# A change to a kernel

A Trainium2 kernel in Tile. Each change is traced through the code before it is run; then its result is given, and at the end why.

## The inputs

From the reference program:

~~~python
D_MODEL = 1024
BATCH = 1
SEQ = 512
DEPTH = 1
DEC_BATCH = 1
DEC_SEQ = 512
PAST_LEN = 128
PLE_DIM = 256
M_HEADS = 4
M_QK = 128
M_V = 256
M_CHUNK = 64
M_CONV = 5
A_HEADS = 8
A_NOPE = 128
A_ROPE = 64
A_V = 128
Q_LORA = 256
KV_LORA = 256
ROPE_THETA = 10000.0
Q_BLOCK = 128
D_FF = -(-(8 * D_MODEL) // (3 * 256)) * 256
EPS = 1e-6
M_QK_W = 2 * M_HEADS * M_QK
M_V_W = M_HEADS * M_V
M_GATE_W = 4 * M_HEADS
MERGE_W = 2 * D_MODEL
IN_SIZES = (M_QK_W, M_V_W, M_V_W, M_GATE_W, Q_LORA, KV_LORA, A_ROPE, MERGE_W)
IN_W = M_QK_W + 2 * M_V_W + M_GATE_W + Q_LORA + KV_LORA + A_ROPE + MERGE_W
kernel_name = "hybrid_mlstm_mla_encoder"
_drawn_inputs = setup_inputs
def setup_inputs(seed: int = 0) -> dict:
    key = jax.random.key(seed)
    ks = jax.random.split(key, 32)
    def nrm(k, shape, scale):
        return jax.random.normal(k, shape, jnp.float32) * scale
    def gain(k, shape):
        return 1.0 + 0.05 * jax.random.normal(k, shape, jnp.float32)
    i_bias = nrm(ks[10], (DEPTH, 2 * M_HEADS), 0.1)
    f_bias = 3.0 + nrm(ks[11], (DEPTH, 2 * M_HEADS), 0.5)
    return {
        "x_prompt": nrm(ks[0], (BATCH, SEQ, D_MODEL), 1.0),
        "x_sample": nrm(ks[1], (DEC_BATCH, DEC_SEQ, D_MODEL), 1.0),
        "p_prompt": nrm(ks[2], (DEPTH, BATCH, SEQ, PLE_DIM), 1.0),
        "p_sample": nrm(ks[3], (DEPTH, DEC_BATCH, DEC_SEQ, PLE_DIM), 1.0),
        "g_mix": gain(ks[4], (DEPTH, D_MODEL)),
        "w_in": nrm(ks[5], (DEPTH, D_MODEL, IN_W), D_MODEL ** -0.5),
        "b_gate": jnp.concatenate([i_bias, f_bias], axis=-1),
        "conv_w": nrm(ks[6], (DEPTH, M_CONV, M_QK_W), M_CONV ** -0.5),
        "g_mhead": gain(ks[7], (DEPTH, M_V_W)),
        "w_mo": nrm(ks[8], (DEPTH, M_V_W, D_MODEL), M_V_W ** -0.5),
        "g_q": gain(ks[9], (DEPTH, Q_LORA)),
        "w_uq": nrm(ks[12], (DEPTH, Q_LORA, A_HEADS * (A_NOPE + A_ROPE)), Q_LORA ** -0.5),
        "g_kv": gain(ks[13], (DEPTH, KV_LORA)),
        "w_ukv": nrm(ks[14], (DEPTH, KV_LORA, A_HEADS * (A_NOPE + A_V)), KV_LORA ** -0.5),
        "w_ao": nrm(ks[15], (DEPTH, A_HEADS * A_V, D_MODEL), (A_HEADS * A_V) ** -0.5),
        "w_out": nrm(ks[16], (DEPTH, D_MODEL, D_MODEL), D_MODEL ** -0.5),
        "g_ffn": gain(ks[17], (DEPTH, D_MODEL)),
        "w_gate": nrm(ks[18], (DEPTH, D_MODEL, D_FF), D_MODEL ** -0.5),
        "w_up": nrm(ks[19], (DEPTH, D_MODEL, D_FF), D_MODEL ** -0.5),
        "w_down": nrm(ks[20], (DEPTH, D_FF, D_MODEL), D_FF ** -0.5),
        "w_ple": nrm(ks[21], (DEPTH, PLE_DIM, D_MODEL), PLE_DIM ** -0.5),
        "w_ple_gate": nrm(ks[22], (DEPTH, D_MODEL, D_MODEL), D_MODEL ** -0.5),
        "g_final": gain(ks[23], (D_MODEL,)),
    }
def setup_inputs(seed=0):
    import zlib
    import numpy as np
    out = dict(_drawn_inputs(seed))
    spreads = {}
    factors = {'g_mhead': 17.293, 'g_q': 8.0, 'g_kv': 8.0, 'g_ffn': 6.006}
    for name, (base, spread) in spreads.items():
        noise = np.random.default_rng([zlib.crc32(name.encode()), seed]).standard_normal(out[name].shape)
        drawn = base * np.exp(spread * noise) if base else spread * noise
        out[name] = __import__('jax').numpy.asarray(drawn.astype(out[name].dtype))
    for name, factor in factors.items():
        out[name] = (out[name] * factor).astype(out[name].dtype)
    return out
~~~

## The kernel

This version passes the check below. Parts that the changes do not touch are left out, as marked.

~~~python
from contextlib import ExitStack
import concourse.bass as bass
import concourse.tile as tile
from concourse import mybir
from concourse._compat import with_exitstack
F32 = mybir.dt.float32
F32R = mybir.dt.float32r
I32 = mybir.dt.int32
AF = mybir.ActivationFunctionType
ALU = mybir.AluOpType
PSUM = bass.MemoryType.PSUM
DRAM = bass.MemoryType.DRAM
P = 128
T = 512
NB = T // P
G = 2
D = 1024
KD = D // P
# ... lines 19 to 23 left out
NEG = -1.0e30
# ... lines 25 to 30 left out
NCOL = 80
W8 = {}
for _n in ["gate"]:
    W8[_n] = 0
for _h in range(MH):
    for _i, _n in enumerate(["q", "k", "v0", "v1", "o0", "o1"]):
        W8[f"{_n}{_h}" if len(_n) == 1 else f"{_n[0]}{2 * _h + int(_n[1])}"] = 1 + 6 * _h + _i
for _i in range(2):
    W8[f"cq{_i}"] = 25 + _i
    W8[f"ckv{_i}"] = 27 + _i
for _i in range(8):
    W8[f"gm{_i}"] = 29 + _i
    W8[f"ga{_i}"] = 37 + _i
    W8[f"mo{_i}"] = 45 + _i
    W8[f"ao{_i}"] = 53 + _i
    W8[f"out{_i}"] = 61 + _i
    W8[f"pg{_i}"] = 69 + _i
for _i in range(NF):
    W8[f"fg{_i}"] = 77 + _i
    W8[f"fu{_i}"] = 77 + NF + _i
NW8 = 77 + 2 * NF
FWD_OFF = [0, 4, 7, 9]
BWD_OFF = [0, 1, 3, 6]
@with_exitstack
def encoder_kernel(ctx: ExitStack, tc: tile.TileContext, a):
    nc = tc.nc
    pinned = [False]
    class Engine:
        def __init__(self, e):
# ... lines 60 to 72 stand in the diff
    ids = [0]
    def nm(s):
        ids[0] += 1
        return f"{s}_{ids[0]}"
    class Slots:
        def __init__(self, name, side=None, **bufs):
            self.ctx = ExitStack()
            self.pool = self.ctx.enter_context(tc.tile_pool(name=name, bufs=1, side=side, reuse_waits="tile"))
# ... lines 81 to 85 left out
    WP = Slots("WP", wst=2, whi=2, wlo=2)
    EV = Slots("EV", ch=2, bk=2)
# ... lines 88 to 94 left out
            t = self.tags[n]
            return self.pool.tile([P, T], F32, name=nm(n), tag=t, bufs=self.bufs[t])
    pb = [None]
    def banks(name, bufs, **tags):
        if pb[0]:
            pb[0].ctx.close()
        pb[0] = Banks(name, bufs, tags) if name else None
    def bank(n="mm"):
# ... lines 103 to 109 stand in the diff
        return cols[:, o : o + 1]
    one = cp.tile([P, 1], F32, name="one")
    GP.memset(one, 1.0)
    onesr = cp.tile([P, P], F32R, name="onesr")
    GP.tensor_copy(out=onesr, in_=one.to_broadcast([P, P]))
    ones = onesr.bitcast(F32)
    rcol = [cp.tile([P, 2 * NB], F32, name=f"rcol{g}") for g in range(G)]
    hg = cp.tile([P, 8], F32, name="hg")
    V.tensor_scalar(out=hg, in0=cols[:, 24:32], scalar1=0.5, scalar2=None, op0=ALU.mult)
    def lo_of(out, src, hi, e=V):
        e.tensor_tensor(out=out, in0=src, in1=hi.bitcast(F32), op=ALU.subtract)
    def split(src, sl, tag, n, e=V):
        hi = sl(tag, n + "h", F32R)
        S.copy(hi, src)
        lo = sl(tag, n + "l", F32R)
        lo_of(lo, src, hi, e)
        return hi, lo
# ... lines 127 to 133 stand in the diff
        lo_of(lo[:, :n], st[:, :n], hi[:, :n])
        return hi, lo
    last_mm = [None]
    def proj1(w, x, nk=KD, off=0, bn="mm", tok=slice(0, T), mid=None):
        whi, wlo = w
        bk = bank(bn)[:, tok]
        for k in range(nk):
            c = slice(off + k * P, off + (k + 1) * P)
            if mid and k == nk - 3:
                mid()
            hi, lo = (v[:, tok] for v in x[k])
            E.matmul(bk, whi[:, c], hi, start=k == 0, stop=False)
            E.matmul(bk, whi[:, c], lo, start=False, stop=False)
            last_mm[0] = E.matmul(bk, wlo[:, c], hi, start=False, stop=k == nk - 1)
        return bk
    def w8(name):
        return weight(a["w8"][W8[name]])
    def rsqrt(src, n, scale):
# ... lines 152 to 155 left out
        V.tensor_scalar(out=v, in0=src, scalar1=scale, scalar2=EPS, op0=ALU.mult, op1=ALU.add)
        sh = tl("ri", I32)
        V.tensor_scalar(out=sh, in0=v.bitcast(I32), scalar1=1, scalar2=None, op0=ALU.logical_shift_right)
        y0 = tl("ry", I32) if w == 8 else sh
        V.tensor_scalar(out=y0, in0=sh, scalar1=-1, scalar2=MAGIC, op0=ALU.mult, op1=ALU.add)
        y = y0.bitcast(F32)
        t = tl("rt")
        V.tensor_tensor(out=t, in0=y, in1=y, op=ALU.mult)
        V.tensor_tensor(out=t, in0=t, in1=v, op=ALU.mult)
        t2 = tl("ru")
        V.scalar_tensor_tensor(out=t2, in0=t, scalar=-10.0 / 3, in1=t, op0=ALU.add, op1=ALU.mult)
        y1 = tl("rx") if w == 8 else y
        V.scalar_tensor_tensor(out=y1, in0=t2, scalar=5.0, in1=y, op0=ALU.add, op1=ALU.mult)
        t = tl("rt")
        V.tensor_tensor(out=t, in0=y1, in1=y1, op=ALU.mult)
        V.scalar_tensor_tensor(out=t, in0=t, scalar=-27.0 / 1024, in1=v, op0=ALU.mult, op1=ALU.mult)
        y2 = tl("rw") if w == 8 else t2
        V.scalar_tensor_tensor(out=y2, in0=t, scalar=0.5625, in1=y1, op0=ALU.add, op1=ALU.mult)
# ... lines 174 to 181 left out
    def spread(r, diag, b0=0, nb=NB):
        rh = sm.tile([P, 8], F32R, name=nm("rh"), tag="rh", bufs=2)[:, 0 : 2 * nb]
        V.tensor_copy(out=rh, in_=r)
        rl = sm.tile([P, 8], F32, name=nm("rl"), tag="rl", bufs=2)[:, 0 : 2 * nb]
        V.tensor_tensor(out=rl, in0=r, in1=rh.bitcast(F32), op=ALU.subtract)
        bc = bank("rbc")[:, b0 * P : (b0 + nb) * P]
        for i, v in enumerate((rh.bitcast(F32), rl)):
            dg = diag()[:, 0 : nb * P]
            V.tensor_tensor(
                out=dg.rearrange("p (a b) -> p a b", a=nb),
                in0=ident[:, None, :].to_broadcast([P, nb, P]),
# ... lines 193 to 197 left out
    def spread_f32(r, b0=0, nb=NB, bn="rbc"):
        bc = bank(bn)
        for i in range(nb):
            E.matmul(
                bc[:, (b0 + i) * P : (b0 + i + 1) * P], r[:, 2 * i : 2 * i + 1].to_broadcast([P, P]), ident,
# ... lines 203 to 215 left out
        def add(self, src, keep=False, tok=slice(0, T)):
            q = self.sl(self.tag, "sq")
            S.activation(out=q[:, tok], in_=src[:, tok], func=AF.Square)
            if self.sq and not keep:
                V.tensor_tensor(out=self.sq[0][:, tok], in0=self.sq[0][:, tok], in1=q[:, tok], op=ALU.add)
            else:
                self.sq.append(q)
        def rstd_bank(self, n, b0=0, nb=NB):
            return rstd_bank(self.sq, n, self.sl, None, b0, nb)
    def gsplit(src, gcol, sl, tag, n):
        hi = sl(tag, n + "h", F32R)
        S.activation(out=hi, in_=src, func=AF.Copy, scale=gcol)
        lo = sl(tag, n + "l", F32R)
        V.scalar_tensor_tensor(out=lo, in0=src, scalar=gcol, in1=hi.bitcast(F32), op0=ALU.mult, op1=ALU.subtract)
        return hi, lo
    LAT = Slots("LAT", "right", raw=8)
    H = Slots("H", h=32, rs=2)
    MC = Slots("MC", sel=2)
    X0 = Slots("X0", x=16, raw=2, tr=15)
    R = Slots("R", "right", r=12, tr=2)
    h, rs1 = [], []
    xs = [[X0("x", "x") for _ in range(KD)] for _ in range(G)]
    def split_x(g):
        h.append([gsplit(xs[g][k], col("g_mix", k), H, "h", "h") for k in range(KD)])
    def norm_x(g):
        q = xs[g]
        for k in range(KD):
            if k in (2, 5):
                GP.tensor_tensor(out=q[k], in0=q[k], in1=q[k], op=ALU.mult)
            else:
                S.activation(out=q[k], in_=q[k], func=AF.Square)
        for i, j, e in ((2, 5, GP), (0, 1, V), (3, 4, GP), (6, 7, V), (0, 3, V), (2, 6, V), (0, 2, V)):
            e.tensor_tensor(out=q[i], in0=q[i], in1=q[j], op=ALU.add)
        t = H("rs", "rs1")
# ... lines 250 to 259 stand in the diff
        return t
    early = {}
    split_x(0)
# ... lines 263 to 269 stand in the diff
    early["cq0", 1] = raw(proj1(wq, h[1]))
    norm_x(0)
    norm_x(1)
    def hproj(w, g, out, bk=None):
        V.tensor_tensor(out=out, in0=rs1[g], in1=proj1(w, h[g]) if bk is None else bk, op=ALU.mult)
        return out
    gsd = [dr.tile([64, T], F32, name=f"gsd{g}") for g in range(G)]
    rid = [dr.tile([16, T], F32, name=f"rid{i}") for i in range(2)]
    lfd = dr.tile([16, T], F32, name="lfd")
    for g in range(G):
        s = EV("ch", "gsb")
        V.tensor_tensor(out=s, in0=early["gate", g], in1=rs1[g], op=ALU.mult)
        S.activation(out=s, in_=s, func=AF.Identity, bias=col("b_gate"))
# ... lines 283 to 290 stand in the diff
            early[n, g] = raw(proj1(w, h[g]))
    X0.close()
    nmr = MC.pool.tile([P, T], F32R, name="nmr")
    mcols = [MC.pool.tile([P, 5, NB, 2, 4], F32, name=f"mcols{g}") for g in range(G)]
    identr = MC.pool.tile([P, P], F32R, name="identr")
    V.tensor_copy(out=identr, in_=ident)
    aug = MC.pool.tile([P, 2, NB, 2], F32, name="aug")
# ... lines 298 to 308 stand in the diff
    def row(n):
        return R("r", n)[0:64]
# ... lines 311 to 317 stand in the diff
    V.reciprocal(out=z, in_=z)
    V.tensor_tensor(out=z, in0=u, in1=z, op=ALU.mult)
    V.tensor_tensor(out=u, in0=z, in1=z, op=ALU.mult)
    V.tensor_scalar(out=q, in0=u, scalar1=1.0 / 17, scalar2=None, op0=ALU.mult)
    for n in (15, 13, 11, 9, 7, 5, 3):
        V.scalar_tensor_tensor(out=q, in0=q, scalar=1.0 / n, in1=u, op0=ALU.add, op1=ALU.mult)
# ... lines 324 to 336 stand in the diff
    ri = row("ri")
    rf = row("rf")
    flip(rf, rf_n)
    flip(ri, ri_n)
    b = row("b")
    rmask = row("rm")
    GP.memset(rmask, 1.0)
    GP.memset(rmask.rearrange("p (a b) -> p a b", a=NB)[:, :, 0:1], 0.0)
    V.tensor_tensor_scan(out=b, data0=rmask, data1=rf, initial=0.0, op0=ALU.mult, op1=ALU.add)
    A = [row(f"A{d}") for d in range(NB)]
    V.tensor_tensor(out=A[0], in0=ri, in1=b, op=ALU.subtract)
    M = row("M")
    mprev = sm.tile([64, 4], F32, name="mprev")
    GP.memset(mprev, 0.0)
# ... lines 351 to 358 left out
    for d in range(1, NB):
        GP.tensor_copy(out=A[d][:, (NB - d) * P : T], in_=A[0][:, (NB - d) * P : T])
# ... lines 361 to 370 left out
    V.tensor_tensor(out=em, in0=b, in1=M, op=ALU.add)
    S.activation(out=em, in_=em, func=AF.Exp, scale=-1.0)
    V.tensor_scalar(out=M, in0=M, scalar1=-1.0, scalar2=None, op0=ALU.mult)
# ... lines 374 to 376 left out
    V.tensor_tensor(out=nmr[64:128], in0=Mn, in1=nmr[0:64].bitcast(F32), op=ALU.subtract)
    for d in range(NB + 1):
        src = A[d] if d < NB else em
        fl = row("fl")
        flip(fl, src)
        tp = bank("tpc")
        for j in range(NB):
            E.transpose(tp[:, j * 64 : (j + 1) * 64], fl[:, j * P : (j + 1) * P], ident[0:64, 0:64])
        t4 = tp[:, 0 : NB * 64].rearrange("p (a d x) -> p a d x", a=NB, d=2)
        for g in range(G):
            V.tensor_copy(out=mcols[g][:, d], in_=t4[:, :, :, 4 * g : 4 * g + 4])
    M1 = Slots("M1", qk=8, tr=4, to=4, va=4, S=8)
    R.close()
    M2 = Slots("M2", w=1, ph=2, pl=2, hm=2)
    hzd = [[dr.tile([P, T], F32, name=f"hzd{g}_{c}") for c in range(8)] for g in range(G)]
    mst = [None] * MH
    def mlstm_proj(hd):
        qk = [[None, None] for _ in range(G)]
        for qi, nme in enumerate(["q", "k"]):
            w = w8(f"{nme}{hd}")
            ch = 4 * qi + hd
            for g in range(G):
# ... lines 399 to 401 left out
                S.activation(out=acc, in_=bk, func=AF.Copy, scale=cw[2])
# ... lines 403 to 408 left out
                S.activation(out=bk, in_=acc, func=AF.Tanh, scale=0.5)
# ... lines 410 to 412 left out
        wv = [w8(f"v{2 * hd + c}") for c in range(2)]
        for g in range(G):
            v2 = [M1("va", "va", F32R, (P, NB, 258)) for _ in range(2)]
            for i in range(2):
                GP.tensor_copy(out=v2[i][:, :, 256:258], in_=aug[:, i])
            bks = [bank(), bank()]
            for i in range(NB):
                out = bks[i // 2][:, 256 * (i % 2) : 256 * (i % 2) + 256]
                tb = slice(i * P, (i + 1) * P)
                for k in range(KD):
                    whi, wlo = wv[k // 4]
                    n = slice(256 * (k % 4), 256 * (k % 4) + 256)
                    hi, lo = h[g][k]
                    E.matmul(out, hi[:, tb], whi[:, n], start=k == 0, stop=False)
                    E.matmul(out, lo[:, tb], whi[:, n], start=False, stop=False)
                    E.matmul(out, hi[:, tb], wlo[:, n], start=False, stop=k == KD - 1)
            for i in range(NB):
# ... lines 430 to 432 left out
                S.activation(out=hi_, in_=src, func=AF.Copy, scale=sc)
                V.scalar_tensor_tensor(
                    out=lo_, in0=src, scalar=sc, in1=hi_.bitcast(F32), op0=ALU.mult, op1=ALU.subtract
# ... lines 436 to 438 left out
        for g in range(G):
            (qh, ql), (kh, kl) = qk[g]
            st = []
            for j in range(NB):
# ... lines 443 to 447 left out
                s = M1("S", "st")
                S.activation(out=s, in_=bk, func=AF.Copy, scale=0.25 * P**-0.5)
                st.append(s)
            sts.append(st)
        to = [[None] * 2 for _ in range(G)]
        for c in range(2):
            w = w8(f"o{2 * hd + c}")
# ... lines 455 to 460 stand in the diff
        st = sts[g]
        hm = M2("hm", "hm", F32, (P, NB, 256))
        ssq = sm.tile([P, NB], F32, name=nm("ssm"), tag="ssm", bufs=2)
        dn = sm.tile([P, 2 * NB], F32, name=nm("dn"), tag="dn", bufs=2)
        rc = sm.tile([P, 2 * NB], F32, name=nm("rc"), tag="rc", bufs=2)
        for d in range(2):
            sel = MC("sel", "sel", F32R, (P, P))
            rw = 32 * d + 4 * g + hd
            GP.tensor_copy(out=sel, in_=esel[:, rw : rw + 1].to_broadcast([P, P]))
# ... lines 470 to 481 left out
            for j in range(NB):
                blocks = range(j, NB) if d == 0 else range(0, j + 1)
                for n, i in enumerate(blocks):
                    src = b1 if i == j else b0
                    S.activation(
# ... lines 487 to 489 left out
                        bias=mcols[g][:, abs(i - j), j, d, hd : hd + 1],
                    )
                lo_i, hi_i = blocks[0], blocks[-1] + 1
                cc = slice(offs[j] * P, (offs[j] + len(blocks)) * P)
                V.tensor_tensor(out=w[:, cc], in0=w[:, cc], in1=st[j][:, lo_i * P : hi_i * P], op=ALU.mult)
            S.copy(phi, w)
            lo_of(plo, w, phi)
            for i in range(NB):
# ... lines 498 to 515 left out
                if d == 0:
                    S.activation(out=hm[:, i, :], in_=bk[:, 0:256], func=AF.Copy, scale=rc[:, e : e + 1])
# ... lines 518 to 520 left out
                        op0=ALU.mult, op1=ALU.add,
                    )
                    S.activation(out=bk[:, 0:256], in_=hm[:, i, :], func=AF.Square, accum_out=ssq[:, i : i + 1])
        rs = rsqrt(ssq, NB, 1.0 / 256)
        for i in range(NB):
            V.tensor_scalar(out=hm[:, i, :], in0=hm[:, i, :], scalar1=rs[:, i : i + 1], scalar2=None, op0=ALU.mult)
        for c in range(2):
            tp = bank("ht")
# ... lines 529 to 536 stand in the diff
        for j, (n, gn, g) in enumerate(pairs):
            sq = [M1("tr", "sq") for _ in range(2)]
            for i in range(2):
                S.activation(out=sq[i], in_=early[f"{n}{i}", g], func=AF.Square)
            GP.tensor_tensor(out=sq[0], in0=sq[0], in1=sq[1], op=ALU.add)
            sumsq(pc[:, 8 * j : 8 * j + 8], sq[:1])
        ro = sm.tile([P, 32], F32, name="ro")
        for j, (n, gn, g) in enumerate(pairs):
# ... lines 545 to 556 left out
    for hd in range(MH):
        for g in range(G):
            if (hd, g) == LATN:
                lat_norms()
            mlstm_chain(hd, g)
        if hd < MH - 1:
            mlstm_proj(hd + 1)
    tmd = [[dr.tile([P, T], F32, name=f"tmd{g}_{c}") for c in range(KD)] for g in range(G)]
    tad = [[dr.tile([P, T], F32, name=f"tad{g}_{c}") for c in range(KD)] for g in range(G)]
    def merge_gate(name, dst, c):
        w = w8(f"{name}{c}")
# ... lines 568 to 574 stand in the diff
    M2.close()
    M1.close()
    MC.close()
    banks("P2", dict(mm=2, pj=1, sc=2, tp=2, av=1), mm="mm", pj="pj", sc="sc", tp="pt", av="av")
    Q = Slots("Q", tr=3, qkv=12, qst=4, p=3, ph=1, pl=1)
    QL = Slots("QL", lat=16)
    lat = {}
    for n in ("ckv", "cq"):
        lat[n] = [[split(early[f"{n}{i}", g], QL, "lat", n) for i in range(2)] for g in range(G)]
    LAT.close()
    WX = Slots("WX", "right", wst=2, s3=2, wp=1)
    vd = [[dr.tile([NB, P, T], F32, name=f"vd{g}{i}") for i in range(2)] for g in range(G)]
    for half in range(2):
        whi, wlo = weight(a["wv"][half])
        for g in range(G):
            for i in range(NB):
                bk = bank()
                for k in range(2):
                    n = slice(T * k, T * k + T)
                    hi, lo = (x[:, i * P : (i + 1) * P] for x in lat["ckv"][g][k])
                    E.matmul(bk, hi, whi[:, n], start=k == 0, stop=False)
                    E.matmul(bk, lo, whi[:, n], start=False, stop=False)
# ... lines 597 to 608 stand in the diff
        V.tensor_tensor(out=r[0:n], in0=src[0:n], in1=cos[0:n], op=ALU.mult)
        s = Q("tr", "rs")
        for i in range(nblk):
            o = i ^ 1
            V.tensor_tensor(
                out=s[32 * o : 32 * o + 32], in0=src[32 * i : 32 * i + 32], in1=sin[32 * i : 32 * i + 32], op=ALU.mult
            )
        V.tensor_tensor(out=r[0:n], in0=r[0:n], in1=s[0:n], op=ALU.add)
        return r
# ... lines 618 to 624 stand in the diff
        for o in (0, 64):
            S.copy(kh[o : o + 64], r[0:64])
        for o in (0, 64):
            V.tensor_tensor(out=kl[o : o + 64], in0=r[0:64], in1=kh[0:64].bitcast(F32), op=ALU.subtract)
        kst.append((kh, kl))
    scale = (128 + 64) ** -0.5
    qst = [[None] * 2 for _ in range(G)]
    def attn_proj(hd, g, wa):
        if hd % 2 == 0:
            r = rope(proj1(wa, lat["cq"][g], 2, 0, "pj"), 4)
            st0 = Q("qst", "qs0", F32R)
            st1 = Q("qst", "qs1", F32R)
            S.copy(st0[0:64], r[0:64])
            S.copy(st1[64:128], r[64:128])
            V.tensor_tensor(out=st0[64:128], in0=r[0:64], in1=st0[0:64].bitcast(F32), op=ALU.subtract)
            V.tensor_tensor(out=st1[0:64], in0=r[64:128], in1=st1[64:128].bitcast(F32), op=ALU.subtract)
            qst[g] = [st0, st1]
        qn = split(proj1(wa, lat["cq"][g], 2, 256, "pj"), Q, "qkv", "qn")
# ... lines 643 to 649 stand in the diff
        (qh, ql), (nh, nl), (vh, vl), q2 = ops
        kh, kl = kst[g]
        ph = Q("ph", "aph", F32R, (P, NB, T))
        pl = Q("pl", "apl", F32R, (P, NB, T))
        for i in range(NB):
            c = slice(i * P, (i + 1) * P)
            bk = bank("sc")
            E.matmul(bk, qh[:, c], nh, start=True, stop=False)
# ... lines 658 to 663 left out
            V.tensor_scalar(out=mx[:, 1:2], in0=mx[:, 0:1], scalar1=-scale, scalar2=None, op0=ALU.mult)
            p = Q("p", "p")
            S.activation(out=p, in_=bk, func=AF.Exp, bias=mx[:, 1:2], scale=scale, accum_out=mx[:, 2:3])
            V.reciprocal(out=mx[:, 3:4], in_=mx[:, 2:3])
            if i != 1:
                S.activation(out=p, in_=p, func=AF.Copy, scale=mx[:, 3:4])
            else:
                V.tensor_scalar(out=p, in0=p, scalar1=mx[:, 3:4], scalar2=None, op0=ALU.mult)
            tp = bank("pt")
            for j in range(NB):
                E.transpose(tp[:, j * P : (j + 1) * P], p[:, j * P : (j + 1) * P], ident)
            tp3 = tp.rearrange("p (a b) -> p a b", a=NB)
            S.copy(ph[:, :, c], tp3)
            lo_of(pl[:, :, c], tp3, ph[:, :, c])
        ob = bank("av")
        for j in range(NB):
            c = slice(j * P, (j + 1) * P)
            E.matmul(ob, vh[:, c], ph[:, j], start=j == 0, stop=False)
            E.matmul(ob, vl[:, c], ph[:, j], start=False, stop=False)
# ... lines 683 to 692 stand in the diff
    def op(name, n, dt):
        return (H if name in ("P1", "P2", "P7", "P6") else late["OP"])("h", n, dt)
    class Ops:
        def __init__(self, raw, tmp, sums):
            self.raw, self.tmp, self.sums = raw, tmp, sums
            self.r, self.t, self.x = {}, {}, {}
        def get(self, n, k):
            if (n, k) not in self.r:
                self.r[n, k] = self.raw({"a": 0, "b": 1, "c": 0, "d": 1}[n], k + 4 * (n in "cd"))
            return self.r[n, k]
        def part(self, name, k):
            if name in ("P1", "P2", "P3"):
# ... lines 705 to 711 stand in the diff
                add(out=t, in0=t, in1=self.get("a", k), op=ALU.subtract)
# ... lines 713 to 721 stand in the diff
            for k in ks:
                if len(x) == k:
                    src = self.part(name, k)
                    hi = op(name, "xh", F32R)
                    S.copy(hi, src)
                    lo = op(name, "xl", F32R)
                    lo_of(lo, src, hi)
                    x.append((hi, lo))
# ... lines 730 to 734 left out
    def wsplit(src):
        n, t = src.shape[-1], wpair()
        hi, lo = t[:, 0:n], t[:, n : 2 * n]
        S.copy(hi, src)
        lo_of(lo, src, hi)
        return hi, lo
    class Seven:
        def __init__(self, srcs, kh, ops, out):
            n = kh * P
# ... lines 744 to 753 stand in the diff
                src = a11
            elif name == "P2":
                src = a12
            elif name == "P7":
                src = WX("s3", "s3")[:, :n]
                GP.tensor_tensor(out=src, in0=a11, in1=a21, op=ALU.add)
                GP.tensor_tensor(out=a21, in0=a21, in1=a22, op=ALU.add)
            elif name == "P6":
                GP.tensor_tensor(out=a11, in0=a11, in1=a21, op=ALU.add)
                src = a11
            elif name == "P5":
                src = a21
            elif name == "Q4":
                src = a22
            else:
                GP.tensor_tensor(out=a12, in0=a12, in1=a11, op=ALU.add)
                src = a12
            return wsplit(src)
        def product(self, name):
            whi, wlo = self.weights(name)
            b, first = {"P1": ("b1", 1), "P6": ("b1", 0), "P5": ("b1", 0), "P3": ("b1", 0), "P2": ("b0", 1),
                        "P7": ("b2", 1), "Q4": ("b2", 0)}[name]
            if first:
                self.bk[b] = bank(b)
            bk = self.bk[b]
            sk = dict(skip_group_check=True)
            for k in range(self.kh):
                c = slice(k * P, (k + 1) * P)
                hi, lo = self.ops.x[name][k]
# ... lines 783 to 788 stand in the diff
        if head:
            order = [(0, "P1"), (0, "P2"), (1, "P1"), (1, "P2"), (0, "P7"), (0, "P6"), (0, "P5"), (0, "Q4"), (1, "P7"), (0, "P3")]
        for i in range(1 if head else 0, len(quads)):
            for n in ("P6", "+P1", "P5", "+P2", "Q4", "+P7", "P3"):
                if n[0] != "+":
                    order.append((i, n))
# ... lines 795 to 807 stand in the diff
            if name in ("P1", "P6", "P5"):
                t = late["OP"]("ev", "u")
                S.copy(t, bk["b1"])
                keep[name] = t
            if name in ("P2", "P5", "Q4"):
                t = keep[{"P2": "P1", "P5": "P5", "Q4": "P6"}[name]]
                b = bk["b0" if name == "P2" else "b2"]
                V.tensor_tensor(out=t, in0=b, in1=t, op=ALU.add if name == "P2" else ALU.subtract)
                put({"P2": (0, 0), "P5": (1, 1), "Q4": (1, 0)}[name], t)
            if name == "P3":
                put((0, 1), bk["b1"])
        return out
    evn = [0]
    def ev4(n):
        evn[0] += 1
# ... lines 823 to 836 stand in the diff
        merge_gate(*bulk.pop(0))
    for hd in range(AH):
        if hd < AH - 1:
            wa = weight(a["wa"][hd + 1])
# ... lines 841 to 852 stand in the diff
    Q.close()
    late["OP"] = Slots("OP", h=24, sg=4, ev=8)
    z1d = [[dr.tile([P, T], F32, name=f"z1d{g}_{c}") for c in range(KD)] for g in range(G)]
    yr = [[None] * KD for _ in range(G)]
    banks("PF", dict(b0=2, b1=3, b2=2, sp=1), b0="b0", b1="b1", b2="b2", sp="sp")
    def put_z(c):
        def put(at, t):
# ... lines 860 to 866 stand in the diff
            cc, g = c + 4 * at[0], at[1]
            z = load4(z1d[g][cc])
            y = load(tad[g][cc], late["OP"] if c == 0 else X2, "sg" if c == 0 else "x")
            V.scalar_tensor_tensor(out=y, in0=y, scalar=1.0, in1=t, op0=ALU.add, op1=ALU.mult)
            V.tensor_tensor(out=y, in0=y, in1=z, op=ALU.add)
            yr[g][cc] = y
        return put
    oops = Ops(lambda g, k: load(ozd[g][k], X2, "x"), lambda: late["OP"]("ev", "t"), lambda n: V if n == "P7" else GP)
    def pair(kind, c, ops, put):
        return ops, lambda: Seven([a["w8"][W8[f"{kind}{i}"]] for i in (c, c + 4)], 4, ops, outputs(put))
    chain([pair("mo", c, hops, put_z(c)) for c in range(4)] + [pair("ao", c, oops, put_y(c)) for c in range(4)])
    y = [[None] * KD for _ in range(G)]
    for g in range(G):
        for k in (0, 4, 1, 5, 2, 6, 3, 7):
            t = yr[g][k]
            hi = H("h", "yh", F32R)
            S.activation(out=hi, in_=t, func=AF.Copy, scale=0.5)
            lo = H("h", "yl", F32R)
            V.scalar_tensor_tensor(out=lo, in0=t, scalar=0.5, in1=hi.bitcast(F32), op0=ALU.mult, op1=ALU.subtract)
            y[g][k] = (hi, lo)
    OP = late["OP"]
    banks("P3", dict(mm=5, tp=1, bc=2), mm="mm", tp="ssc", bc="rbc")
# ... lines 889 to 902 left out
        V.scalar_tensor_tensor(out=t, in0=x2[g][k], scalar=col("g_ffn", k), in1=rs2[g], op0=ALU.mult, op1=ALU.mult)
        return t
    h2 = Ops(hn, lambda: OP("ev", "t"), lambda n: GP if n == "Q4" else V)
    def spread2(g):
        rs2[g] = spread_f32(r2[g])
    def out_proj(g, c, mid=None):
        bk = proj1(w8(f"out{c}"), y[g], mid=mid)
        x = load(a[f"x{g}"][c], X2, "x", "x2")
        V.tensor_tensor(out=x, in0=x, in1=bk, op=ALU.add)
# ... lines 912 to 915 left out
    pp, wple = [], []
    for c in range(KD):
        pinned[0] = c == KD - 1
        out_proj(1, c, {0: lambda: sums(0), 1: lambda: spread2(0)}.get(c))
        if c == 0:
            inv(0)
        if 2 <= c < 6:
            h2.need("P1", [c - 2])
            h2.need("P2", [c - 2])
        if c == 3:
            pp = [[split(load(a[f"p{g}"][k], OP, "ev"), OP, "h", "pl") for k in range(2)] for g in range(G)]
# ... lines 927 to 933 stand in the diff
    todo = [(c, g) for c in range(KD) for g in range(G)]
# ... lines 935 to 946 stand in the diff
    inv(1)
    emb(1)
    spread2(1)
    emb(2)
    for k in range(4):
        h2.get("b", k)
        h2.get("d", k)
        emb(1)
        h2.need("P7", [k])
        emb(1)
    emb(len(todo))
    pinned[0] = False
    for n in ("P6", "P3", "P5", "Q4"):
        h2.need(n)
    banks("PF", dict(b0=2, b1=3, b2=2, sp=1), b0="b0", b1="b1", b2="b2", sp="sp")
    actd = {}
    sgn = [0]
    def sg_tile():
        sl_, tag = ((H, "rs"), (OP, "sg"), (EV, "ch"), (OP, "sg"), (EV, "bk"))[sgn[0] % 5]
        sgn[0] += 1
        return sl_(tag, "sg")
    def gate_up(f1, f2):
        sg, ac = {}, {}
        def gate(at, t):
            sg[at] = sg_tile()
            S.activation(out=sg[at], in_=t, func=AF.Silu)
        def up(at, t):
            e = V if at == (0, 1) else GP
            e.tensor_tensor(out=sg[at], in0=sg[at], in1=t, op=ALU.mult)
            ac[at] = sg[at]
            if len(ac) == 4:
                a_, b_, c_, d_ = (ac[x] for x in ((0, 0), (0, 1), (1, 0), (1, 1)))
                t1, t3, t2, t4 = (OP("ev", "t") for _ in range(4))
                GP.tensor_tensor(out=t1, in0=a_, in1=b_, op=ALU.subtract)
                GP.tensor_tensor(out=t3, in0=b_, in1=d_, op=ALU.subtract)
                GP.tensor_tensor(out=t2, in0=t3, in1=a_, op=ALU.subtract)
# ... lines 983 to 989 stand in the diff
    class Loaded:
        def __init__(self, f0, nk):
            self.f0, self.nk, self.x = f0, nk, {}
        def need(self, name):
            if name not in self.x:
                self.x[name] = []
                for j in range(self.nk):
                    src = load(actd[self.f0 + j, name], OP, "ev")
                    hi = op(name, "xh", F32R)
                    S.copy(hi, src)
                    lo = op(name, "xl", F32R)
                    lo_of(lo, src, hi)
                    self.x[name].append((hi, lo))
    def add_to(c1, c2):
        def put(to, b, op=ALU.add):
            V.tensor_tensor(out=to, in0=to, in1=b, op=op)
        def out(name, bk):
            if name == "P1":
                put(x2[0][c1], bk["b1"])
            elif name == "P2":
                put(x2[0][c1], bk["b0"])
            elif name == "P6":
                put(x2[0][c2], bk["b1"], ALU.subtract)
            elif name == "P5":
                put(x2[1][c2], bk["b1"], ALU.subtract)
                put(x2[1][c2], bk["b2"])
            elif name == "Q4":
                put(x2[0][c2], bk["b2"])
            elif name == "P3":
# ... lines 1019 to 1026 left out
    quads, f0 = [], 0
    for nf in FF_PARTS:
        for j in range(nf // 2):
            quads += gate_up(f0 + j, f0 + j + nf // 2)
        f0 += nf
    f0 = 0
    for pi, nf in enumerate(FF_PARTS):
        quads += down(pi, f0, nf // 2)
        f0 += nf
    chain(quads, head=True)
    banks("P4", dict(mm=5, tp=1, bc=2), mm="mm", tp="ssc", bc="rbc")
    x3 = [[None] * KD for _ in range(G)]
    for c in range(KD):
        for g in range(G):
            x3[g][c] = split(x2[g][c], H, "h", "x")
# ... lines 1042 to 1048 stand in the diff
        for k in range(KD):
            if mid and k == 4:
                mid()
            whi, wlo = ws[k // 4]
            c = slice(k % 4 * P, k % 4 * P + P)
            hi, lo = (v[:, tok] for v in x[k])
            E.matmul(bk, whi[:, c], hi, start=k == 0, stop=False)
            E.matmul(bk, whi[:, c], lo, start=False, stop=False)
            E.matmul(bk, wlo[:, c], hi, start=False, stop=k == KD - 1)
        return bk
    def embed(c, g, bk, tok=slice(0, T), bp=None, keep=False):
        bp = load(emd[g][c], OP, "ev") if bp is None else bp
        t, x = sl("h", "pt")[:, tok], x2[g][c][:, tok]
        S.activation(out=t, in_=bk, func=AF.Tanh, scale=0.5)
        V.scalar_tensor_tensor(out=t, in0=t, scalar=1.0, in1=bp[:, tok], op0=ALU.add, op1=ALU.mult)
        V.scalar_tensor_tensor(out=x, in0=t, scalar=0.5, in1=x, op0=ALU.mult, op1=ALU.add)
        ss[g].add(x2[g][c], keep, tok)
    def finish(g, cs, b0=0, nb=NB):
        tok, n = slice(b0 * P, (b0 + nb) * P), nb * P
        per = T // n
        for c0 in range(cs[0], cs[-1] + 1, per):
            ob = sl("h", "o")
            for i in range(per):
                c = c0 + i
                V.scalar_tensor_tensor(
# ... lines 1074 to 1080 stand in the diff
    def spread3(g, b0=0, nb=NB):
        rs2[g] = spread_f32(r2[g], b0, nb)
    for c in range(LEAD):
        w = halves(c)
        for g in range(G):
            embed(c, g, proj2(w, x3[g]))
    for c in range(LEAD, KD):
        embed(c, 0, proj2(halves(c), x3[0]))
    w = halves(LEAD)
    pinned[0] = True
# ... lines 1091 to 1093 left out
        bk = proj2(w, x3[1], mid=(lambda: sums(0)) if s == 0 else (lambda: spread3(0)) if s == 1 else None)
# ... lines 1095 to 1103 left out
    bps = [load(emd[1][c], OP, "ev") for c in range(KD - 2, KD)]
    toks = [slice(0, T // 2), slice(T // 2, T)]
    H0 = NB // 2
    bk = [proj2(ws[0], x3[1], toks[0])]
# ... lines 1108 to 1128 left out
    rs2[1] = rs_
    finish(1, list(range(KD)), H0, H0)
    pinned[0] = False
    OP.close()
    H.close()
    EV.close()
    WP.close()
    X2.close()
# ... lines 1137 to 1142 stand in the diff
    import numpy as np
    f = np.float32
    i = {k: np.asarray(v) for k, v in inputs.items()}
    def chunked(w):
        k, n = w.shape
        return np.ascontiguousarray(w.reshape(k // P, P, n // P, P).transpose(2, 1, 0, 3)).reshape(n // P, P, k)
    def tr(x):
        return np.ascontiguousarray(x.T).reshape(-1, P, T)
# ... lines 1151 to 1157 left out
    for hd in range(MH):
# ... lines 1159 to 1162 left out
    w8 = chunked(np.concatenate(cols_, axis=1))
    for hd in range(MH):
        v = w_in[:, 1024 + 256 * hd : 1024 + 256 * hd + 256].reshape(2, 4, P, 256)
        w8[W8[f"v{2 * hd}"] : W8[f"v{2 * hd}"] + 2] = v.transpose(0, 2, 1, 3).reshape(2, P, D)
    assert w8.shape == (NW8, P, D), w8.shape
# ... lines 1168 to 1174 left out
    for hd in range(AH):
# ... lines 1176 to 1178 left out
    wple = chunked(i["w_ple"][0]).reshape(2, 4, P, 256).transpose(0, 2, 1, 3).reshape(2, P, 1024)
# ... lines 1180 to 1183 left out
    cols = np.zeros((P, NCOL), f)
    def put(name, v):
        o, n = COLS[name]
        cols[:, o : o + n] = v
    for n in ("g_mix", "g_ffn", "g_final", "g_mhead", "g_q", "g_kv"):
        put(n, i[n].reshape(-1, P).T)
    cols[64:72, COLS["b_gate"][0]] = i["b_gate"][0][0:8]
    cols[96:104, COLS["b_gate"][0]] = i["b_gate"][0][8:16]
# ... lines 1192 to 1194 left out
    cos, sin = np.cos(ang).astype(f), np.sin(ang).astype(f)
    s, t = np.meshgrid(ar(P), ar(P), indexing="ij")
    mask = np.stack([np.where(t < s, f(NEG), f(0)), np.where(t > s, f(NEG), f(0))])
    esel = (ar(P)[:, None] % 64 == ar(64)[None, :]).astype(f)
    d = dict(
        x0=tr(i["x_prompt"][0]), x1=tr(i["x_sample"][0]), p0=tr(i["p_prompt"][0, 0]), p1=tr(i["p_sample"][0, 0]),
        w8=w8, wa=wa, wv=wv, wple=wple, cols=cols, ident=np.eye(P, dtype=f),
        cos=np.concatenate([cos] * 4), sin=np.concatenate([sin, -sin] * 2),
        mask=mask, esel=esel,
# ... lines 1204 to 1220 left out
~~~

## The check

Each version is built for the chip and then run in the instruction-level simulator with its race detector on. The run must end, and the outputs must be finite and agree with the reference within bounds. A version can fail by a data race, a semaphore race, a deadlock, NaN or inf, wrong values, a read of memory that it has not written, or a refusal by the build. The simulator fills memory that was never written with NaN and refuses most reads of bytes that still belong to an earlier tile. Tile gives a tile its slot at its first write; tiles of one tag take their slots in the order in which the code first writes them, while other ready work may be reordered; a deadlock over slots is found when the kernel is built.

## Change 1, to the kernel above

~~~diff
--- before.py
+++ after.py
@@ -60,13 +60,19 @@
             self.e = e
         def __getattr__(self, name):
             f = getattr(self.e, name)
+            if not pinned[0]:
+                return f
             def call(*args, **kw):
                 r = f(*args, **kw)
-                if pinned[0]:
-                    tc.keep_in_program_order(r)
+                tc.keep_in_program_order(r)
                 return r
             return call
     V, S, E, GP = (Engine(e) for e in (nc.vector, nc.scalar, nc.tensor, nc.gpsimd))
+    queued = [False]
+    def dma(out, in_):
+        r = nc.sync.dma_start(out, in_)
+        if queued[0]:
+            tc.keep_in_program_order(r)
     cp = ctx.enter_context(tc.tile_pool(name="const", bufs=1))
     sm = ctx.enter_context(tc.tile_pool(name="sm", bufs=1))
     dr = ctx.enter_context(tc.tile_pool(name="dr", bufs=1, space=DRAM))
@@ -103,7 +109,7 @@
         return pb[0](n)
     banks("P1", dict(mm=2, sc=2, tp=2, bc=2), mm="mm", sc="sT nm", tp="ssc tpc vtp ht", bc="bc bd rbc")
     cols = cp.tile([P, NCOL], F32, name="cols")
-    nc.sync.dma_start(cols, a["cols"])
+    dma(cols, a["cols"])
     ident = cp.tile([P, P], F32, name="ident")
     def col(name, i=0):
         o = COLS[name][0] + i
@@ -127,7 +133,7 @@
     def weight(src):
         n = src.shape[-1]
         st = WP("wst", "wst", F32, (P, 1024))
-        nc.sync.dma_start(st[:, :n], src)
+        dma(st[:, :n], src)
         hi = WP("whi", "whi", F32R, (P, 1024))
         S.copy(hi[:, :n], st[:, :n])
         lo = WP("wlo", "wlo", F32R, (P, 1024))
@@ -250,10 +256,10 @@
         S.copy(t, rstd_bank(q[:1], D, X0, rcol[g]))
         rs1.append(t)
     for k in range(KD):
-        nc.sync.dma_start(xs[0][k], a["x0"][k])
+        dma(xs[0][k], a["x0"][k])
         if k == 0:
             wg = w8("gate")
-    nc.sync.dma_start(ident, a["ident"])
+    dma(ident, a["ident"])
     def raw(bk, sl=LAT):
         t = sl("raw", "raw")
         S.copy(t, bk)
@@ -263,7 +269,7 @@
     early["gate", 0] = raw(proj1(wg, h[0]), X0)
     wq = w8("cq0")
     for k in range(KD):
-        nc.sync.dma_start(xs[1][k], a["x1"][k])
+        dma(xs[1][k], a["x1"][k])
     early["cq0", 0] = raw(proj1(wq, h[0]))
     split_x(1)
     early["gate", 1] = raw(proj1(wg, h[1]), X0)
@@ -283,8 +289,8 @@
         for d in range(2):
             for i in range(2):
                 lo = 64 + 32 * i + 4 * d
-                nc.sync.dma_start(rid[i][8 * d + 4 * g : 8 * d + 4 * g + 4], s[lo : lo + 4])
-        nc.sync.dma_start(gsd[g], s[0:64])
+                dma(rid[i][8 * d + 4 * g : 8 * d + 4 * g + 4], s[lo : lo + 4])
+        dma(gsd[g], s[0:64])
     for n in ("cq1", "ckv0", "ckv1"):
         w = w8(n)
         for g in range(G):
@@ -298,11 +304,11 @@
     GP.memset(aug, 0.0)
     GP.memset(aug[:, 0, :, 0:1], 1.0)
     esel = MC.pool.tile([P, 64], F32, name="esel")
-    nc.sync.dma_start(esel, a["esel"])
+    dma(esel, a["esel"])
     masks = []
     for d in range(2):
         st = R("tr", "mst")
-        nc.sync.dma_start(st[:, 0:P], a["mask"][d])
+        dma(st[:, 0:P], a["mask"][d])
         m = MC.pool.tile([P, P], F32R, name=f"mask{d}")
         V.tensor_copy(out=m, in_=st[:, 0:P])
         masks.append(m)
@@ -311,7 +317,7 @@
     def dense(n):
         return R.pool.tile([P, 64], F32, name=n)
     lf, u, z, q = dense("lf"), dense("u"), dense("z"), dense("q")
-    nc.sync.dma_start(lf, rid[1].rearrange("r (c t) -> (r c) t", c=8))
+    dma(lf, rid[1].rearrange("r (c t) -> (r c) t", c=8))
     V.scalar_tensor_tensor(out=u, in0=lf, scalar=-1.0, in1=lf, op0=ALU.mult, op1=ALU.min)
     S.activation(out=u, in_=u, func=AF.Exp)
     V.tensor_scalar(out=z, in0=u, scalar1=2.0, scalar2=None, op0=ALU.add)
@@ -324,13 +330,13 @@
     V.scalar_tensor_tensor(out=q, in0=q, scalar=1.0, in1=z, op0=ALU.add, op1=ALU.mult)
     V.tensor_scalar(out=lf, in0=lf, scalar1=0.0, scalar2=None, op0=ALU.min)
     V.scalar_tensor_tensor(out=lf, in0=q, scalar=-2.0, in1=lf, op0=ALU.mult, op1=ALU.add)
-    nc.sync.dma_start(lfd.rearrange("r (c t) -> (r c) t", c=8), lf)
+    dma(lfd.rearrange("r (c t) -> (r c) t", c=8), lf)
     ri_n = row("rin")
     rf_n = row("rfn")
     for t, r in ((ri_n, rid[0]), (rf_n, lfd)):
         GP.memset(t, 0.0)
         for d in range(2):
-            nc.sync.dma_start(t[32 * d : 32 * d + 8], r[8 * d : 8 * d + 8])
+            dma(t[32 * d : 32 * d + 8], r[8 * d : 8 * d + 8])
     def flip(dst, src):
         V.tensor_copy(out=dst[0:32], in_=src[0:32])
         V.tensor_copy(out=dst[32:64], in_=src[32:64, ::-1])
@@ -455,6 +461,8 @@
             for g in range(G):
                 to[g][c] = hproj(w, g, M1("to", "to"))
                 S.activation(out=to[g][c], in_=to[g][c], func=AF.Tanh, scale=0.5)
+                hc = hg[:, 2 * hd + c : 2 * hd + c + 1]
+                S.activation(out=to[g][c], in_=to[g][c], func=AF.Identity, scale=hc, bias=hc)
         mst[hd] = (sts, va, to)
     def mlstm_chain(hd, g):
         sts, va, to = mst[hd]
@@ -529,8 +537,8 @@
             for i in range(NB):
                 E.transpose(tp[:, i * P : (i + 1) * P], hm[:, i, c * P : (c + 1) * P], ident)
             zt = EV("ch", "hz")
-            V.scalar_tensor_tensor(out=zt, in0=to[g][c], scalar=1.0, in1=tp, op0=ALU.add, op1=ALU.mult)
-            nc.sync.dma_start(hzd[g][2 * hd + c], zt)
+            V.tensor_tensor(out=zt, in0=to[g][c], in1=tp, op=ALU.mult)
+            dma(hzd[g][2 * hd + c], zt)
     def lat_norms():
         pairs = [(n, gn, g) for n, gn in (("ckv", "g_kv"), ("cq", "g_q")) for g in range(G)]
         pc = bank("ssc")
@@ -568,7 +576,7 @@
         for g in range(G):
             t = hproj(w, g, EV("bk", "tg"))
             S.activation(out=t, in_=t, func=AF.Tanh, scale=0.5)
-            nc.sync.dma_start(dst[g][c], t)
+            dma(dst[g][c], t)
     bulk = [(n, d, c) for c in range(KD) for n, d in (("gm", tmd), ("ga", tad))]
     for _ in range(BULK[0]):
         merge_gate(*bulk.pop(0))
@@ -597,12 +605,12 @@
                     E.matmul(bk, hi, wlo[:, n], start=False, stop=k == 1)
                 t = EV(("ch", "bk")[i % 2], "av")
                 S.copy(t, bk)
-                nc.sync.dma_start(vd[g][half][i], t)
+                dma(vd[g][half][i], t)
     ozd = [[dr.tile([P, T], F32, name=f"ozd{g}_{c}") for c in range(AH)] for g in range(G)]
     cos = Q.pool.tile([P, T], F32, name="cos")
-    nc.sync.dma_start(cos, a["cos"])
+    dma(cos, a["cos"])
     sin = Q.pool.tile([P, T], F32, name="sin")
-    nc.sync.dma_start(sin, a["sin"])
+    dma(sin, a["sin"])
     def rope(src, nblk):
         n = 32 * nblk
         r = Q("tr", "rp")
@@ -618,7 +626,7 @@
     kst = []
     for g in range(G):
         gs = Q("tr", "gs")
-        nc.sync.dma_start(gs[0:64], gsd[g])
+        dma(gs[0:64], gsd[g])
         r = rope(gs, 2)
         kh = Q.pool.tile([P, T], F32R, name=f"kh{g}")
         kl = Q.pool.tile([P, T], F32R, name=f"kl{g}")
@@ -643,7 +651,7 @@
         kn = split(proj1(wa, lat["ckv"][g], 2, 512, "pj"), Q, "qkv", "kn")
         vt = Q("tr", "avt")
         c = hd % 4 * P
-        nc.sync.dma_start(vt.rearrange("p (a b) -> p a b", a=NB), vd[g][hd // 4].rearrange("a p c -> p a c")[:, :, c : c + P])
+        dma(vt.rearrange("p (a b) -> p a b", a=NB), vd[g][hd // 4].rearrange("a p c -> p a c")[:, :, c : c + P])
         vn = split(vt, Q, "qkv", "vn", GP)
         return qn, kn, vn, qst[g][hd % 2]
     def attn(hd, g, ops):
@@ -683,10 +691,10 @@
             E.matmul(ob, vh[:, c], pl[:, j], start=False, stop=j == NB - 1)
         o = EV("ch", "oz")
         S.copy(o, ob)
-        nc.sync.dma_start(ozd[g][hd], o)
+        dma(ozd[g][hd], o)
     def load(src, sl=EV, tag="bk", n="ld"):
         t = sl(tag, n)
-        nc.sync.dma_start(t, src)
+        dma(t, src)
         return t
     late = {}
     NAMES = ("P1", "P2", "P7", "P6", "P5", "Q4", "P3")
@@ -705,7 +713,7 @@
                 return self.get({"P1": "a", "P2": "c", "P3": "d"}[name], k)
             add = self.sums(name).tensor_tensor
             if name == "P7":
-                t = self.t[k] = self.tmp()
+                t = self.t[k] = self.tmp() or self.get("b", k)
                 add(out=t, in0=self.get("b", k), in1=self.get("d", k), op=ALU.subtract)
             elif name == "P6":
                 t = self.t[k]
@@ -713,9 +721,13 @@
             elif name == "P5":
                 t = self.get("a", k)
                 add(out=t, in0=t, in1=self.get("b", k), op=ALU.subtract)
-            else:
+            elif k in self.t:
                 t = self.t[k]
                 add(out=t, in0=t, in1=self.get("c", k), op=ALU.add)
+            else:
+                t = self.get("c", k)
+                add(out=t, in0=t, in1=self.get("a", k), op=ALU.subtract)
+                add(out=t, in0=t, in1=self.get("d", k), op=ALU.subtract)
             return t
         def need(self, name, ks=range(4)):
             x = self.x.setdefault(name, [])
@@ -744,10 +756,10 @@
             st = []
             for sl, src in zip((WP, WX), srcs):
                 t = sl("wst", "wst", F32, (P, 1024))
-                nc.sync.dma_start(t[:, : 2 * n], src)
+                dma(t[:, : 2 * n], src)
                 st += [t[:, 0:n], t[:, n : 2 * n]]
             self.st, self.n, self.kh, self.ops, self.out = st, n, kh, ops, out
-            self.bk = {}
+            self.bk, self.hook = {}, None
         def weights(self, name):
             n, (a11, a12, a21, a22) = self.n, self.st
             if name == "P1":
@@ -783,6 +795,8 @@
                 E.matmul(bk, whi[:, c], hi, start=bool(first) and k == 0, stop=False, **sk)
                 E.matmul(bk, whi[:, c], lo, start=False, stop=False, **sk)
                 E.matmul(bk, wlo[:, c], hi, start=False, stop=k == self.kh - 1, **sk)
+            if name == "P3" and self.hook:
+                self.hook()
             self.out(name, self.bk)
     def chain(quads, head=False, look=4):
         order = [(0, n) for n in ("P1", "P2", "P7")]
@@ -795,13 +809,18 @@
                 elif i + 1 < len(quads):
                     order.append((i + 1, n[1:]))
         made = {}
+        queued[0] = True
+        def make(i):
+            if i < len(quads) and i not in made:
+                made[i] = quads[i][1]()
         for at, (q, n) in enumerate(order):
             for i, m in order[at : at + look + 1]:
                 quads[i][0].need(m)
-            for i, m in order[at : at + 2]:
-                if i not in made:
-                    made[i] = quads[i][1]()
+            make(q)
+            if n == "P3":
+                made[q].hook = lambda q=q: make(q + 2)
             made[q].product(n)
+        queued[0] = False
     def outputs(put):
         keep = {}
         def out(name, bk):
@@ -823,14 +842,15 @@
         return EV(("ch", "bk")[evn[0] % 2], n)
     def load4(src):
         t = ev4("ld")
-        nc.sync.dma_start(t, src)
+        dma(t, src)
         return t
+    stage = [(H, "rs"), (H, "rs"), (EV, "bk"), (EV, "bk")]
+    raws = [0]
     def hraw(g, k):
-        t = load(hzd[g][k], X2, "x")
-        S.activation(out=t, in_=t, func=AF.Copy, scale=hg[:, k : k + 1])
-        return t
-    tmps = [(H, "rs"), (H, "rs"), (EV, "bk"), (EV, "bk")]
-    hops = Ops(hraw, lambda: (lambda s: s[0](s[1], "t"))(tmps.pop(0)), lambda n: V if n == "P7" else GP)
+        raws[0] += 1
+        return load(hzd[g][k], *stage[raws[0] % 4])
+    hops = Ops(hraw, None, lambda n: V if n == "P7" else GP)
+    hops.tmp = lambda: None
     wa = weight(a["wa"][0])
     ops = [attn_proj(0, g, wa) for g in range(G)]
     for _ in range(BULK[1]):
@@ -841,12 +861,15 @@
         else:
             QL.close()
             X2 = Slots("X2", "right", x=16)
-            for n in ("P1", "P2", "P7"):
-                hops.need(n)
+            hops.r, hops.t = {}, {}
+            hops.raw = lambda g, k: load(hzd[g][k], X2, "x")
         for g in range(G):
             attn(hd, g, ops[g])
             if hd < AH - 1:
                 ops[g] = attn_proj(hd + 1, g, wa)
+            if hd in HOPS:
+                for n in ("P1", "P2", "P7", "P6"):
+                    hops.need(n, [2 * HOPS.index(hd) + g])
         for _ in range(BULK[2 + hd]):
             merge_gate(*bulk.pop(0))
     assert not bulk
@@ -860,7 +883,7 @@
             cc, g = c + 4 * at[0], at[1]
             m = load4(tmd[g][cc])
             V.scalar_tensor_tensor(out=m, in0=m, scalar=1.0, in1=t, op0=ALU.add, op1=ALU.mult)
-            nc.sync.dma_start(z1d[g][cc], m)
+            dma(z1d[g][cc], m)
         return put
     def put_y(c):
         def put(at, t):
@@ -927,7 +950,7 @@
         if c == 5:
             st = [sl_("wst", "wst", F32, (P, 1024)) for sl_ in (WX, WX)]
             for i in range(2):
-                nc.sync.dma_start(st[i], a["wple"][i])
+                dma(st[i], a["wple"][i])
             wpn[0] = 2
             wple.append(wsplit(st[0][:, 0:T]))
     emd = [[dr.tile([P, T], F32, name=f"emd{g}_{c}") for c in range(KD)] for g in range(G)]
@@ -935,12 +958,12 @@
     def emb(n):
         for _ in range(n):
             c, g = todo.pop(0)
-            if c // 2 == len(wple):
+            while len(wple) < min(4, c // 2 + 2):
                 i = len(wple)
                 wple.append(wsplit(st[i // 2][:, i % 2 * T : i % 2 * T + T]))
             t = ev4("em")
             S.copy(t, proj1(wple[c // 2], pp[g], 2, (c % 2) * 256))
-            nc.sync.dma_start(emd[g][c], t)
+            dma(emd[g][c], t)
     emb(2)
     sums(1)
     emb(1)
@@ -983,7 +1006,7 @@
                 GP.tensor_tensor(out=t4, in0=t2, in1=c_, op=ALU.add)
                 for n, t_ in zip(NAMES, (a_, c_, t3, t2, t1, t4, d_)):
                     actd[f1, n] = dr.tile([P, T], F32, name=nm("actd"))
-                    nc.sync.dma_start(actd[f1, n], t_)
+                    dma(actd[f1, n], t_)
         def make(kind, put):
             return h2, lambda: Seven([a["w8"][W8[f"{kind}{f}"]] for f in (f1, f2)], 4, h2, outputs(put))
         return [make("fg", gate), make("fu", up)]
@@ -1042,7 +1065,7 @@
     ss = [SumSq(sl, "h") for _ in range(G)]
     def halves(c):
         st = (WP, WX)[c % 2]("wst", "wst", F32, (P, 1024))
-        nc.sync.dma_start(st, a["w8"][W8[f"pg{c}"]])
+        dma(st, a["w8"][W8[f"pg{c}"]])
         return [wsplit(st[:, j * T : (j + 1) * T]) for j in range(2)]
     def proj2(ws, x, tok=slice(0, T), mid=None):
         bk = bank()[:, tok]
@@ -1074,7 +1097,7 @@
                     out=ob[:, i * n : (i + 1) * n], in0=x2[g][c][:, tok], scalar=col("g_final", c), in1=rs2[g],
                     op0=ALU.mult, op1=ALU.mult,
                 )
-            nc.sync.dma_start(
+            dma(
                 a[f"out{g}"][c0 : c0 + per][:, :, tok].rearrange("c p t -> p c t"),
                 ob.rearrange("p (c t) -> p c t", c=per),
             )
@@ -1137,6 +1160,7 @@
     WX.close()
     banks(None, None)
 LEAD = 2
+HOPS = (4, 5)
 LATN = (3, 0)
 BULK = [10, 2, 1, 1, 0, 2, 0, 0, 0, 0]
 def _layout(inputs):
~~~

### Trace

1. The hunks, in the diff's order.
 - `Engine.__getattr__` returns the bare method unless `pinned[0]`. A new `dma` wraps `nc.sync.dma_start` and keeps the transfer in program order while `queued[0]` is set. All printed transfers move to it.
 - `mlstm_proj`: `to` gets a second activation, Identity, with scale and bias `hc`. `mlstm_chain`: `zt = to * tp`, stored to `hzd`.
 - `Ops.part`: P7 may work in place on "b", and Q4 has a branch without `self.t`.
 - `Seven`/`chain`: a hook after the P3 matmuls, with `make(q + 2)`.
 - `hops`: raws are staged in H `rs` and EV `bk`, needed at hd 4 and 5, and reset at hd 7 to load from X2.
 - `emb`: `wple` is split one ahead. `HOPS = (4, 5)`.

2. `Engine`. Is a method fetched while unpinned and called while pinned? `add = self.sums(name).tensor_tensor` is fetched and called inside one `part` call, and `pinned` changes only between top-level statements. The other printed calls fetch and call at once. The set of pinned instructions is the same. The sync transfers were never wrapped before, and outside `chain` they stay free.

3. Gate scaling. Before: `zt = (to + 1) * tp`, then `hraw` multiplied by `hg[:, k]` with k the channel. Now `to = hc * tanh + hc` with `hc = hg[:, 2*hd+c]`, then times `tp`, stored at `hzd[g][2*hd + c]`. For hd 0, c 1 that is column 1; for hd 3, c 1 it is column 7. Channel and column agree, and both load paths now omit the scale, so it is applied once. `hg` is written once from `cols[:, 24:32]`, long before. The Trainium skill's ScalarE page gives `func(scale * in + bias)` with [P,1] pointer operands for both, so the operand form is legal. `zt` has one SBUF and one PSUM input on VectorE, which is allowed.

4. Values of the hops sums. For one k in the early pass: P1 reads a, P2 reads c. P7: `self.tmp() or self.get("b", k)` takes tile b, since `hops.tmp` returns None; it becomes b-d and is `self.t[k]`. P6 makes t = b-d-a. Does P5 later read a spoiled b? P5 does `a - b` through `get`, and `hops.r, hops.t = {}, {}` at hd 7 empties the cache, so a and b are reloaded from `hzd`, which nobody rewrites. P5 gives a' = a-b. Q4 finds no t: c - a' - d = c-a+b-d. The old value was (b-d-a)+c, the same. This needs P5 before Q4.

5. Is P5 always before Q4? Chain order for quad 0 is P1, P2, P7, P6, (1,P1), P5, (1,P2), Q4, (1,P7), P3. The look-ahead window walks forward, so need("P5") for all four k precedes need("Q4"). P3 reads d unmodified, since Q4 writes only c. P1, P2, P7 and P6 are already in `hops.x`, which is not reset, so neither the altered a nor the altered c reaches them. For `oops` and `h2` the tmp returns a tile and `k in self.t` holds, giving the old path.

6. Indices of the early pass. `2 * HOPS.index(hd) + g` gives 0, 1 at hd 4 and 2, 3 at hd 5. In `need`, `len(x) == k` holds each time: 0, 1, 2, 3. All four lists reach length 4.

7. Slots of H `h`. There are 32, all held by h (2 groups, 8 chunks, hi and lo). Is h still read after hd 4? `merge_gate` reads it through `hproj`. BULK is [10,2,1,1,0,2,0,...]: 10+2+1+1+0+2 = 16, the length of `bulk`, and the last two are popped at hd 3. So h and rs1 have no reader past hd 3. The early pass takes 4 names x 4 k x 2 = 32 tiles, exactly the tag's count, and the next user (`yh`, `yl`) comes after the chain.

8. Staging slots. `raws` is incremented first, so per k: a at index 1 (H rs), c at 2 (EV bk), b at 3 (EV bk), d at 0 (H rs). H rs order: a0, d0, a1, d1. a1 and d1 take the slots of a0 and d0; a0's last reader is P6 of k 0, already traced, and d0's is P7. EV bk order: c0, b0, c1, b1; c0 is last read by P2's split, b0 by P6's. Every earlier tile ends before its successor's first write in code order. Does attention take `bk` in between? At hd 4 and 5 it takes EV `ch` for `oz`; no bulk is left. No cycle there.

9. X2 `x`: the late hops raws are a, b, c, d for 4 k = 16 tiles in 16 slots. `put_z` takes none. `oops` begins only at quad 4 (look-ahead reaches it from quad 3), after every hops sum and split of quad 0 is traced. The slots come free in code order.

10. Could the kept DMA order hang the chain? A kept load can hang the queue only if something it waits for, its slot or the data it reads for instance, waits on something behind it. Weights: quad 0 and 1 fill both slots of WP `wst` and of WX `wst`. `make(2)` runs in the hook of (0,P3), after `self.weights("P3")` made its GP add and `wsplit`, the last accesses to quad 0's `st`. So the load waits only on earlier code. A middle trip, q = 3, makes 5 after 3's P3, the same. At the last two quads `i < len(quads)` stops it. Each `make(q)` on entry finds the quad made, or makes quads 0 and 1. With `head`, (1,P1) and (1,P2) come before 0's P3 and make(2) still follows it.

11. Other DMAs in the chain: `load4` slots wait on earlier stores or sums; `actd` stores follow their sums; `Loaded.need` keeps its place in the walk. z1d is stored in the mo quads before the ao quads load it. Program order is itself a feasible order for these, so no cycle is seen.

12. `emb`: at c 0 it splits wple[1], at c 2 wple[2], at c 4 wple[3]. `min(4, ...)` gives i // 2 of 0, 1, 1, and `st` has two tiles. The body of `wpair` is left out. At c 2 the live pairs are 1 and 2; pair 0's reads (c 0, 1) are already traced. Tags whi and wlo have two slots each and the out projections are finished, so the printed lines show no pair needed past its slot. This stays the least certain of the places.

13. Space: no new pool or tag appears, and no count grows. Hidden lines touch neither staging nor order.

14. Weighing: no fault followed from any step. The riskiest new access is Q4's `c - a - d`, which is right only because P5 has already turned a into a-b; the order tuple `("P6", "+P1", "P5", "+P2", "Q4", "+P7", "P3")` together with the reset of `hops.r` closes it. The kept DMA order and the unseen `wpair` leave a small remainder for a slot deadlock. The forecast is a pass.

Verdict before the run: it passes the check (chance of passing: 86 in 100).

### Result

The version passed the check.

## Why change 1 passed

A near version deadlocked:

~~~text
DeadlockException: Deadlock detected!
Tile xl_2055_11008 (needed by I-11009, InstTensorTensor from kernel.py::126) is waiting for a slot of tag 'h' of pool 'OP' (bufs=24); all of that tag's slots are held by hn_1941_10590, xh_2032_10950, xh_2034_10954, xh_2036_10958, xh_2038_10962, xh_2040_10967, xh_2042_10972, xh_2044_10977, xh_2046_10982, xh_2048_10988, xh_2050_10994, xh_2052_11000, xh_2054_11006, xl_2033_10952, xl_2035_10956, xl_2037_10960, xl_2039_10964, xl_2041_10969, xl_2043_10974, xl_2045_10979, xl_2047_10984, xl_2049_10990, xl_2051_10996, xl_2053_11002.
[cut]
~~~

From that version to this one:

~~~diff
--- before.py
+++ after.py
@@ -722,4 +722,7 @@
                 t = self.get("a", k)
                 add(out=t, in0=t, in1=self.get("b", k), op=ALU.subtract)
+            elif k in self.t:
+                t = self.t[k]
+                add(out=t, in0=t, in1=self.get("c", k), op=ALU.add)
             else:
                 t = self.get("c", k)
@@ -807,5 +810,5 @@
                     order.append((i + 1, n[1:]))
         made = {}
-        queued[0] = False
+        queued[0] = True
         def make(i):
             if i < len(quads) and i not in made:
@@ -859,5 +862,5 @@
             QL.close()
             X2 = Slots("X2", "right", x=16)
-            hops.r = {}
+            hops.r, hops.t = {}, {}
             hops.raw = lambda g, k: load(hzd[g][k], X2, "x")
         for g in range(G):
~~~

The easiest place to break is tag `h` of pool `OP`, 24 slots. `op` sends `h2`'s P3, P5 and Q4 operands there: 3 names x 4 k x 2 = 24 tiles, so every `hn` tile in that tag must be dead before the last `lo`. `elif k in self.t:` secures this. For `h2` it makes `src` the tile `self.t[k]`, taken from `OP("ev", "t")`. The last read of `c` is then the add, ahead of the split.

The near version lacks that branch, so `src` is `self.get("c", k)` itself. Its message lists 12 `xh`, 11 `xl` and `hn_1941_10590`: 24 holders. The waiting tile, `xl_2055_11008`, is the 24th operand tile, the `lo` of Q4 at k = 3. `lo_of(lo, src, hi)` needs a slot and reads `src`; `hn_1941_10590` is likely that `src`, chunk 3 of `c`. The instruction then waits for a tile that only its own read can release. The slot rule comes from the message, the tile order from the code.

`hops` still takes the else branch: its raws sit in `X2`, not in `OP`, and `hops.r, hops.t = {}, {}` stops stale tiles from choosing the new branch.

On a chip. No chip run of this version is shown, and a pass in the simulator leaves that open.

The trace in hindsight. The forecast was right. Two side claims are false, though neither changes the verdict. Step 7 says that the next user of H `h` after the early pass is `yh`, `yl`, after the chain; `op` also sends the P1, P2, P7 and P6 operands of `oops` there, 32 tiles, inside the chain. Step 9 says that the look-ahead reaches quad 4 from quad 3; with `look=4`, `(4, "P1")` is already in the window at `(2, "Q4")`, which is still after quad 0's sums and splits. Step 5 decided the case: "`k in self.t` holds, giving the old path" is the line that matters, but it was used only for values. The 24 slots of `OP` tag `h` were never counted against 24 operand tiles plus a live `hn`, so the main risk was closed without being seen. Step 14 credits "the reset of `hops.r`"; the same line's `hops.t` reset is needed too for the else branch. The result settles for the checker the kept transfer order (steps 10, 11) and the `wple` split ahead. Step 12 left the latter open on the hidden `wpair`. Step 13 made a claim about left-out lines.

To carry over. When a change makes a sum in place in a raw tile instead of a temporary, check whether that raw shares a tag with the split outputs that read it. Count the outputs plus the still-live source against the tag's slots.
